# A change to a kernel

A Trainium2 kernel in raw Bass. Each change is traced through the code before it is run; then its result is given, and at the end why.

## The inputs

From the reference program:

~~~python
D_MODEL = 1024
BATCH = 1
SEQ = 256
DEPTH = 1
MEM_LEN = 256
N_BRANCH = 3
MIX_W = D_MODEL // 2
CONV_K = 3
SB_HEADS = 8
SB_HEAD_DIM = MIX_W // SB_HEADS
SB_BLOCK = 128
RET_HEADS = 4
RET_HEAD_DIM = MIX_W // RET_HEADS
RET_CHUNK = 128
XA_HEADS = 4
XA_HEAD_DIM = D_MODEL // XA_HEADS
D_FF = 4 * D_MODEL
ROPE_BASE = 10000.0
EPS = 1e-6
SPLIT_POINTS = tuple(MIX_W * i for i in range(1, 11))
IN_COLS = 10 * MIX_W + N_BRANCH * D_MODEL
DEPTH_2 = 2
N_A_LAYERS = DEPTH_2 // 2
N_B_LAYERS = DEPTH_2 - N_A_LAYERS
DN_ALPHA = (2 * DEPTH_2) ** 0.25
DN_BETA = (8 * DEPTH_2) ** -0.25
SSD_EXPAND = 2
SSD_D_INNER = SSD_EXPAND * D_MODEL
SSD_HEAD_DIM = 64
SSD_N_HEADS = SSD_D_INNER // SSD_HEAD_DIM
SSD_N_GROUPS = 8
SSD_HEADS_PER_GROUP = SSD_N_HEADS // SSD_N_GROUPS
SSD_D_STATE = 128
SSD_CONV = 4
SSD_CHUNK = 128
SSD_GN = SSD_N_GROUPS * SSD_D_STATE
SSD_CONV_DIM = SSD_D_INNER + 2 * SSD_GN
SSD_IN_DIM = 2 * SSD_D_INNER + 2 * SSD_GN + SSD_N_HEADS
SSD_DT_MIN = 0.001
def setup_inputs(seed=0):
    out = dict(first_inputs(seed))
    for name, value in second_inputs(seed + 1).items():
        if name != "x":
            out[name + "_2"] = value
    return out
def setup_inputs(seed=0):
    import zlib
    import numpy as np
    out = dict(_drawn_inputs(seed))
    spreads = {}
    factors = {'b_gate': 8.0,
     'conv_b': 5.17,
     'ret_norm_g': 8.0,
     'norm_xa_g': 8.0,
     'norm_mem_g': 8.0,
     'norm_mlp_g': 3.18,
     'ssd_conv_b_2': 5.761,
     'ssd_D_2': 3.034,
     'ssd_norm_g_2': 7.69,
     'kv_norm_g_2': 8.0,
     'q_norm_g_2': 8.0,
     'ffn_conv_b_2': 6.644}
    for name, (base, spread) in spreads.items():
        noise = np.random.default_rng([zlib.crc32(name.encode()), seed]).standard_normal(out[name].shape)
        drawn = base * np.exp(spread * noise) if base else spread * noise
        out[name] = __import__('jax').numpy.asarray(drawn.astype(out[name].dtype))
    for name, factor in factors.items():
        out[name] = (out[name] * factor).astype(out[name].dtype)
    return out
~~~

## The kernel

This version passes the check below. Parts that the changes do not touch are left out, as marked.

~~~python
import math
from contextlib import ExitStack
import concourse.bass as bass
import numpy as np
from concourse import mybir
F32 = mybir.dt.float32
F32R = mybir.dt.float32r
I32 = mybir.dt.int32
ALU = mybir.AluOpType
ACT = mybir.ActivationFunctionType
AX_X = mybir.AxisListType.X
P = 128
T = 256
NT = T // P
D = 1024
KD = D // P
MIX = D // 2
SB_HEADS, SB_DIM = 8, 64
RET_HEADS, RET_DIM = 4, 128
XA_HEADS, XA_DIM = 4, 256
D_FF = 4 * D
INNER = 2 * D
SSD_HEADS, SSD_P, SSD_GROUPS = 32, 64, 8
XBC = INNER + 2 * SSD_GROUPS * P
MLA_HEADS, NOPE, ROPE = 8, 128, 64
Q_RANK, KV_RANK = 384, 256
FFN = 2816
FFN_TILES = FFN // P
ALPHA = 4 ** 0.25
# ... lines 30 to 39 stand in the diff
    for h in range(SSD_HEADS):
        steps.append(("head", h))
        if h % 8 == 2 and h > 8:
            steps += [("none", 0), ("norm", h // 8 - 1)]
        if h % 8 == 3 and h > 8:
            steps += [("none", 0), ("yT", h // 8 - 1)]
    steps.append(("tail", SSD_HEADS))
# ... lines 47 to 53 stand in the diff
    c = np.zeros((P, C_END), np.float32)
    c[:, C_IDENT:C_TRI] = np.eye(P)
# ... lines 56 to 63 stand in the diff
    a[:, A_M3:A_D3] = np.concatenate([strict, np.ones((P, P)), strict], 1)
    gamma = np.log1p(-np.exp2(-5.0 - np.arange(RET_HEADS)))
    for h in range(RET_HEADS):
        rel = np.arange(T)[None, :] - i[:, None]
        decay = np.where(rel >= 0, np.exp(np.maximum(rel, 0) * gamma[h]), 0.0) * RET_DIM ** -0.5
        a[:, A_D3 + h * TRI:A_D3 + (h + 1) * TRI] = np.concatenate([decay, decay[:, :P]], 1)
    half = RET_DIM // 2
# ... lines 71 to 80 left out
        self.units, self.at = [], {}
        self.drains, self.fills = [0] * 8, [0] * 8
        self.use = {}
        self.turn, self.summed = 0, 0
    def unit(self, key, w, k0, kt, c0, n):
        assert key not in self.at, key
        self.at[key] = len(self.units)
        self.units.append((w.rearrange("(k p) n -> p k n", p=P)[:, k0:k0 + kt, c0:c0 + n], kt, n))
    def gemm(self, key, unit, bank=None):
        if bank is None:
            bank, self.turn = self.turn, (self.turn + 1) % 4
        assert key not in self.use, key
        self.use[key] = (bank, self.drains[bank], ("unit", self.at[unit]))
        self.drains[bank] += 1
    def small(self, key, bank):
        assert key not in self.use, key
        self.use[key] = (bank, self.drains[bank], ("fill", self.fills[bank]))
# ... lines 98 to 100 left out
        assert key not in self.use, key
        self.use[key] = (bank, self.drains[bank], (signal, value))
# ... lines 103 to 176 left out
    def quad(name, weights, kchunks, banks):
        for k in range(kchunks):
            for c in range(2):
                p.unit((name, k, c), weights, 4 * k, 4, 512 * c, 512)
        p.sums(name, [(name, kchunks - 1, c) for c in range(2)], banks)
# ... lines 182 to 206 left out
    def mlp_up(g):
        p.unit(("up", g), w["w_up"][0], 0, KD, 256 * g, 256)
        p.gemm(("up", g), ("up", g), g % 3)
    def mlp_down(g):
        p.unit(("down", g), w["w_down"][0], 2 * g, 2, 0, D)
# ... lines 212 to 260 left out
        up, down = w["ffn_up_2"][layer], w["ffn_down_2"][layer]
# ... lines 262 to 311 left out
def build(nc, w, out):
    plan_ = plan(w)
    use, at, units = plan_.use, plan_.at, plan_.units
    ctx = ExitStack()
    with ctx:
        def sb(name, shape, dt=F32):
            return ctx.enter_context(nc.sbuf_tensor(name, shape, dt))
        def sem(name):
            return ctx.enter_context(nc.semaphore(name))
        with ExitStack() as landing:
            raw = [landing.enter_context(nc.sbuf_tensor(f"raw{i}", [P, UNIT], F32)) for i in range(SLOTS)]
        wlo = [sb(f"wlo{i}", [P, UNIT], F32R) for i in range(SLOTS)]
        whi = [sb(f"whi{i}", [P, UNIT], F32R) for i in range(SLOTS)]
# ... lines 325 to 331 stand in the diff
        rows = sb("rows", [P, 4, D])
        xn = sb("xn", [P, NT, D])
# ... lines 334 to 348 stand in the diff
            n = int(np.prod(shape))
            assert off + n <= ARENA, (off, n)
# ... lines 351 to 354 left out
        ident, tri, mask3, invf = cst[:, C_IDENT:C_TRI], cst[:, C_TRI:C_MASK], cst[:, C_MASK:C_BIG], cst[:, C_INVF:C_END]
# ... lines 356 to 374 left out
        pvraw = room(S0, 5, P)
        memN = room(8320, NT, D)
        h1N = room(6272, NT, D)
        hN = room(10368, NT, D)
# ... lines 379 to 384 left out
        bcT, xsN, szN = room(0, 16, T), room(4096, NT, INNER), room(8192, NT, INNER)
# ... lines 386 to 389 left out
        dec = [room(14336 + TRI * b, TRI) for b in range(3)] + [crow[:, :]]
# ... lines 391 to 398 left out
        bank = [ctx.enter_context(nc.psum_tensor(f"bank{i}", [P, 512], F32)) for i in range(8)]
        landed = [sem(f"landed{i}") for i in range(SLOTS)]
        hi_split, lo_split = sem("hi_split"), sem("lo_split")
        unit_used = sem("unit_used")
        bank_summed = sem("bank_summed")
        filled = [sem(f"filled{i}") for i in range(8)]
        drained = [sem(f"drained{i}") for i in range(8)]
        x_in = [sem(f"x_in{t}") for t in range(NT)]
        ident_in = sem("ident_in")
        cst_in, cst_a_in, pv_in = sem("cst_in"), sem("cst_a_in"), sem("pv_in")
        mem_in, small_in, pos_in = sem("mem_in"), sem("small_in"), sem("pos_in")
        row_in = [sem(f"row_in{s}") for s in range(4)]
        act_step, dve_step = sem("act_step"), sem("dve_step")
        pool_step = sem("pool_step")
        x_hi = sem("x_hi")
# ... lines 414 to 426 stand in the diff
        def view(buf, kt, n):
            return buf[:, 0:kt * n].rearrange("p (k n) -> p k n", k=kt)
        def wait_bank(eng, key):
            b, _, (kind, n) = use[key]
            if kind == "unit":
                eng.wait_ge(unit_used, n + 1)
            elif kind == "fill":
                eng.wait_ge(filled[b], n + 1)
            else:
                eng.wait_ge({"sb_av": sb_av, "ssd_y": ssd_y, "m_o": m_o, "bank_summed": bank_summed}[kind], n)
            return bank[b]
        def wait_drained(eng, key):
            b, n, _ = use[key]
            eng.wait_ge(drained[b], n + 1)
# ... lines 441 to 449 left out
        def _(sp):
            x_tiles = w["x"][0].rearrange("(t p) n -> p t n", p=P)
            sp.dma_start(xn[:, 0, :], x_tiles[:, 0, :]).then_inc(x_in[0], 16)
            for u, (src, kt, n) in enumerate(units):
                if u >= SLOTS:
                    sp.wait_ge(unit_used, u - SLOTS + 1)
                sp.dma_start(view(raw[u % SLOTS], kt, n), src).then_inc(landed[u % SLOTS], 16)
# ... lines 457 to 463 stand in the diff
        def _(pool):
            def row(slot, vector, n=D):
                dst = rows[:, slot:slot + n // D, :].rearrange("p s n -> p (s n)")
                pool.dma_start(dst, vector.partition_broadcast(P)).then_inc(row_in[slot], 16)
            powers = [0]
            def rsqrt_tiles():
                for t in range(NT):
                    powers[0] += 1
                    pool.wait_ge(ms_ready, powers[0])
                    nc.gpsimd.tensor_tensor(rstd[:, t:t + 1], ms[:, t:t + 1], mhalf[:, t:t + 1], ALU.pow).then_inc(rstd_ready, 1)
            def rsqrt(n, first=0):
# ... lines 475 to 477 left out
                nc.gpsimd.tensor_tensor(rstd[:, c], ms[:, c], mhalf[:, c], ALU.pow).then_inc(rstd_ready, 1)
            def after_norm(n):
                pool.wait_ge(normed, 4 * (n + 1))
# ... lines 481 to 483 left out
            rsqrt_tiles()
            blocks = [(0, 0, w["ssd_conv_w_2"].rearrange("a j (c p) -> (a j c) p", p=P)),
                      (3, 8, w["ffn_conv_b_2"].rearrange("a (c p) -> (a c) p", p=P)),
# ... lines 487 to 493 stand in the diff
            for blk, r0, src in blocks:
                pool.dma_start(pvraw[r0:r0 + src.shape[0], blk, :], src).then_inc(pv_in, 16)
            pos = w["positions_2"][0].rearrange("(t p o) -> p t o", p=P, o=1)
            for t in range(NT):
                pool.dma_start(pos_i[:, t:t + 1], pos[:, t, :]).then_inc(pos_in, 16)
# ... lines 499 to 505 stand in the diff
            pool.dma_start(row_ret, w["ret_norm_g"][0].partition_broadcast(P)).then_inc(small_in, 16)
            rsqrt(8)
# ... lines 508 to 511 left out
            after_norm(0)
            row(0, w["final_g"])
            rsqrt_tiles()
# ... lines 515 to 535 stand in the diff
            rsqrt(2, 2)
            rsqrt_tiles()
            rsqrt_tiles()
        @block.scalar
        def _(act):
            A = nc.scalar.activation
            steps, parts, nxt = [0], [0], [0]
            def mark(ins):
                ins.then_inc(act_step, 1)
                steps[0] += 1
            def chain(ins):
                mark(ins)
                act.wait_ge(act_step, steps[0])
            def split(u):
                _, kt, n = units[u]
# ... lines 551 to 556 left out
            def part(dst, src):
                A(dst, src, ACT.Copy).then_inc(x_hi, 1)
                parts[0] += 1
            def part_bank(dst, key, n=2):
                part(dst, pair(wait_bank(act, key), n))
            def copy_bank(dst, key, src):
                b = wait_bank(act, key)
                A(dst, src(b), ACT.Copy).then_inc(drained[use[key][0]], 1)
            def xT_parts(name, dst):
                for j in range(4):
                    part_bank(dst[:, 2 * j:2 * j + 2, :], (name, j))
            act.dma_start(xn[:, 1, :], w["x"][0].rearrange("(t p) n -> p t n", p=P)[:, 1, :]).then_inc(x_in[1], 16)
            act.dma_start(ident, w["constants"][:, C_IDENT:C_TRI]).then_inc(ident_in, 16)
# ... lines 570 to 572 left out
            for name, dst in (("sq", sqT), ("sk", skT)):
                for j in range(2):
                    hi()
# ... lines 576 to 582 stand in the diff
            A(identr[:, :], ident, ACT.Copy).then_inc(cst_r, 1)
            A(bigr[:, :], cst[:, C_BIG:C_INVF], ACT.Copy).then_inc(cst_r, 1)
            act.wait_ge(sin_arg, 2)
            A(sinm[:, :, :], sinm[:, :, :], ACT.Sin).then_inc(sin_done, 1)
            A(cosm[:, :, :], cosm[:, :, :], ACT.Sin).then_inc(sin_done, 1)
# ... lines 588 to 662 left out
            for k in range(XA_HEADS + 3):
# ... lines 664 to 666 left out
                if 1 <= k <= XA_HEADS:
# ... lines 668 to 670 left out
                    for t in range(NT):
                        e = A(xp[i % 2][:, t, :], b[:, T * t:T * t + T], ACT.Exp, bias=nmx[:, i % 2, t:t + 1],
                              scale=XA_DIM ** -0.5, accum_out=rsum[:, i % 2, t:t + 1])
                    e.then_inc(drained[use[("xs", i)][0]], 1)
                if 2 <= k <= XA_HEADS + 1:
                    copy_bank(xpT[k % 2], ("xp", k - 2), pair)
                if k >= 3:
# ... lines 678 to 684 stand in the diff
                A(up_r[g % 3], pair(b), ACT.Relu).then_inc(drained[g % 3], 1)
                wait_drained(act, key)
                A(up_s[g % 3], up_r[g % 3], ACT.Square).then_inc(up_sq, 1)
                act.wait_ge(up_sq, g + 1)
                A(r_hi[:, 2 * (g % 3):2 * (g % 3) + 2, :], up_s[g % 3], ACT.Copy).then_inc(x_hi, 1)
# ... lines 690 to 708 left out
            for m in range(16):
# ... lines 710 to 717 left out
                for ct in range(2):
                    A(scv[m % 2][:, ct, :], b[:, T * ct:T * ct + T], ACT.Identity, scale=pv[:, 96 + tile + ct:97 + tile + ct],
                      bias=pv[:, 520 + tile + ct:521 + tile + ct])
                A(spad[m % 2][:, :, 3:3 + T], pair(b), ACT.Copy).then_inc(drained[use[key][0]], 1)
                if m == 0:
                    wait_drained(act, "dt")
                    chain(A(dtv[:, :, :], dtb[:, :, :], ACT.Abs))
                    chain(A(dtv[:, :, :], dtv[:, :, :], ACT.Exp, scale=-1.0))
                    A(dtv[:, :, :], dtv[:, :, :], ACT.Ln, bias=1.0).then_inc(dt_log, 1)
                    act.wait_ge(small_in, 96)
# ... lines 728 to 734 stand in the diff
            xs_copy(6)
            nc.scalar.preload_act_table_set("exp_and_others")
            for u in range(SSD_UNITS):
# ... lines 738 to 756 stand in the diff
                            tile = 4 * (h % 2) + 2 * j
                            if h >= 2:
                                act.wait_ge(unit_used, at[("so", h - 2, 1)] + 1)
# ... lines 760 to 762 left out
            def ffn_first(layer, g, x):
# ... lines 764 to 768 left out
                for ct in range(2):
                    tile = FFN_TILES * x + 2 * g + ct
                    wcol, bcol = 128 + 132 * layer + 88 + tile, 392 + 44 * layer + tile
                    A(fcv[p_][x][:, ct, :], b[:, T * ct:T * ct + T], ACT.Identity, scale=pv[:, wcol:wcol + 1],
                      bias=pv[:, bcol:bcol + 1])
# ... lines 774 to 846 left out
        def _(dve):
            V = nc.vector
            steps, parts, nxt, powers = [0], [0], [0], [0]
            def mark(ins):
                ins.then_inc(dve_step, 1)
                steps[0] += 1
            def chain(ins):
                mark(ins)
                dve.wait_ge(dve_step, steps[0])
# ... lines 856 to 865 left out
            def part(dst_lo, src, dst_hi):
                parts[0] += 1
                dve.wait_ge(x_hi, parts[0])
                return V.tensor_tensor(dst_lo, src, dst_hi.bitcast(F32), ALU.subtract)
# ... lines 870 to 872 left out
            def xT_parts(name, lo_, hi_):
                for j in range(4):
                    part_bank(lo_, hi_, (name, j), slice(2 * j, 2 * j + 2))
            def done(key):
                return drained[use[key][0]]
# ... lines 878 to 882 left out
            def inverse(n, eps, rms, first=0):
                dve.wait_ge(dve_step, steps[0])
                c = slice(first, first + n)
                if rms:
                    chain(V.tensor_tensor(msq[:, c], mv[:, c, 0], mv[:, c, 0], ALU.mult))
                    V.scalar_tensor_tensor(ms[:, c], msq[:, c], eps, mv[:, c, 1], ALU.add, ALU.add).then_inc(ms_ready, 1)
                else:
                    V.tensor_scalar(ms[:, c], mv[:, c, 1], eps, None, ALU.add).then_inc(ms_ready, 1)
                powers[0] += 1
                return powers[0]
            def wait_inverse(k):
                dve.wait_ge(rstd_ready, k)
            halves = (slice(0, 512), slice(512, D))
            def tile_inverse(t, eps, rms):
                dve.wait_ge(dve_step, steps[0])
                m, v = mv[:, t, 0:1], mv[:, t, 1:2]
                if rms:
                    chain(V.tensor_tensor(msq[:, t:t + 1], m, m, ALU.mult))
                    V.scalar_tensor_tensor(ms[:, t:t + 1], msq[:, t:t + 1], eps, v, ALU.add, ALU.add).then_inc(ms_ready, 1)
                else:
                    V.tensor_scalar(ms[:, t:t + 1], v, eps, None, ALU.add).then_inc(ms_ready, 1)
# ... lines 904 to 907 left out
            def rms_out(dst, src, slot, uses, last=NT - 1):
                dve.wait_ge(row_in[slot], 16 * uses)
                for t in range(NT):
                    wait_inverse(powers[0] - (NT - 1) + t)
# ... lines 912 to 925 stand in the diff
                    wait_drained(dve, key)
                    mark(V.bn_stats(bn[:, t, c, :], x_))
                    if c == 1:
                        dve.wait_ge(dve_step, steps[0])
                        mark(V.bn_aggr(mv[:, t, :], bn[:, t, 0:2, :]))
                        tile_inverse(t, eps, rms)
                        if after_tile is not None and t == 0:
                            after_tile()
            def layer_norm(name, gain, bias, alpha=ALPHA):
                def scale(t):
                    mark(V.scalar_tensor_tensor(xn[:, t, :], xn[:, t, :], mv[:, t, 0:1], rows[:, gain[0], :], ALU.subtract, ALU.mult))
                dve.wait_ge(row_in[gain[0]], 16 * gain[1])
                dve.wait_ge(row_in[bias[0]], 16 * bias[1])
                residual(name, LN_EPS, False, alpha, lambda: scale(0))
                for t in range(NT):
                    if t:
                        scale(t)
                    wait_inverse(powers[0] - (NT - 1) + t)
                    dve.wait_ge(dve_step, steps[0])
                    for c in halves:
                        V.scalar_tensor_tensor(xn[:, t, c], xn[:, t, c], rstd[:, t:t + 1], rows[:, bias[0], c], ALU.mult, ALU.add)\
                            .then_inc(normed, 1)
# ... lines 948 to 1118 left out
            for k in range(XA_HEADS + 3):
# ... lines 1120 to 1130 left out
                        V.tensor_scalar(xp[i % 2][:, t, :], xp[i % 2][:, t, :], rinv[:, i % 2, t:t + 1], None, ALU.mult)\
                            .then_inc(xa_p, 1)
                if k >= 3:
# ... lines 1134 to 1143 stand in the diff
                dve.wait_ge(x_hi, mlp_parts + g + 1)
                V.tensor_tensor(r_lo[:, s, :], up_s[g % 3], r_hi[:, s, :].bitcast(F32), ALU.subtract).then_inc(up_lo, 1)
            for g in range(2):
                lo()
                mlp_part(g)
            lo()
            for g in range(2, MLP_GROUPS):
                lo()
# ... lines 1152 to 1164 stand in the diff
                key = ("bc", m) if m < 8 else ("xc", m - 8)
# ... lines 1166 to 1184 stand in the diff
                        y = scv[m % 2][:, ct, :]
                        ins = V.scalar_tensor_tensor(y, spad[m % 2][:, ct, tap:tap + T], pv[:, 32 * tap + tile + ct:32 * tap + tile + ct + 1],
                                                     y, ALU.mult, ALU.add)
                        if tap:
                            mark(ins)
                    if tap:
                        dve.wait_ge(dve_step, steps[0])
                ins.then_inc(s_conv, 1)
                if m == 0:
                    b = wait_bank(dve, "dt")
                    V.tensor_tensor(dtb[:, :, :], b[:, 0:2 * SSD_HEADS].rearrange("p (t h) -> p t h", t=NT),
                                    row_dt[:, :].unsqueeze(1).to_broadcast([P, NT, SSD_HEADS]), ALU.add).then_inc(done("dt"), 1)
# ... lines 1197 to 1220 left out
            def gate(q):
                for t in range(NT):
                    y = yN[q % 2][:, t, :]
                    wait_drained(dve, ("y", q, t))
                    wait_drained(dve, ("zz", q, t))
                    mark(V.tensor_tensor(y, y, szN[:, t, MIX * q:MIX * q + MIX], ALU.mult))
            def group_stats(q):
                dve.wait_ge(dve_step, steps[0])
                groups = [(2 * t + g, yN[q % 2][:, t, 256 * g:256 * g + 256]) for t in range(NT) for g in range(2)]
                for i, y in groups:
                    mark(V.bn_stats(bn[:, i, 0, :], y))
# ... lines 1232 to 1238 stand in the diff
                gains = rows[:, 2:4, :].rearrange("p s n -> p (s n)")
                for t in range(NT):
# ... lines 1241 to 1245 left out
            prepare(0)
            for u in range(SSD_UNITS):
# ... lines 1248 to 1253 stand in the diff
                            add_sums(q - 1)
                        wait_drained(dve, ("row", h))
                        b = wait_bank(dve, ("CB", h // 4))
                        V.tensor_tensor(dec[h % 4], dec[h % 4], b[:, 0:TRI], ALU.mult)\
                            .then_inc(done(("CB", h // 4)) if h % 4 == 3 else s_w, 1)
# ... lines 1259 to 1275 left out
            def ffn_taps(layer, g, x):
                key = ("fu", layer, g, x)
                wait_drained(dve, key)
                for tap in (1, 0):
                    for ct in range(2):
# ... lines 1281 to 1283 left out
                        ins = V.scalar_tensor_tensor(y, fpad[g % 2][x][:, ct, tap:tap + T], pv[:, wcol:wcol + 1], y, ALU.mult, ALU.add)
# ... lines 1285 to 1353 left out
            for a in range(4):
# ... lines 1355 to 1357 left out
                cs = [c_[:, :, :].unsqueeze(2).to_broadcast([P, NT, 2, 32]) for c_ in (cosm, sinm)]
# ... lines 1359 to 1366 left out
            scale = (NOPE + ROPE) ** -0.5
            blocks = (slice(0, P), slice(P, TRI))
            for k in range(MLA_HEADS + 3):
                if k < MLA_HEADS:
                    b = wait_bank(dve, ("ms", k))
                    V.scalar_tensor_tensor(mss[k % 2], b[:, 0:TRI], scale, mask3, ALU.mult, ALU.add).then_inc(done(("ms", k)), 1)
# ... lines 1373 to 1382 left out
                if k >= 4 and k % 2 == 0:
                    j = (k - 4) // 2
# ... lines 1385 to 1391 stand in the diff
            ffn(1)
            layer_norm(lambda c, t: ("ffn", 1, c, t), (1, 4), (2, 4))
        @block.tensor
        def _(pe):
            M = nc.tensor.matmul
            halves_normed = [0]
            def claim(key):
                b, n, _ = use[key]
                if n:
                    pe.wait_ge(drained[b], n)
                return bank[b]
            def fill(key):
                return filled[use[key][0]]
            def three(o, a_hi, a_lo, b_hi, b_lo, start, stop_):
                M(o, a_hi, b_hi, start=start, stop=False)
                M(o, a_hi, b_lo, start=False, stop=False)
                return M(o, a_lo, b_hi, start=False, stop=stop_)
            def weights(u):
                _, kt, n = units[u]
                pe.wait_ge(lo_split, u + 1)
                return view(whi[u % SLOTS], kt, n), view(wlo[u % SLOTS], kt, n), kt, n
            def b_unit(u, x_hi_, x_lo_, outs, tile0=0, ready=None):
                w_hi, w_lo, kt, n = weights(u)
                for c in range(n // P):
                    if c % 2 == 0:
                        b = outs(c // 2)
                    o = b[:, T * (c % 2):T * (c % 2) + T]
                    for k in range(kt):
                        if ready is not None and c == 0:
                            ready(tile0 + k)
                        cs = slice(P * c, P * c + P)
                        last = three(o, w_hi[:, k, cs], w_lo[:, k, cs], x_hi_[:, tile0 + k, :], x_lo_[:, tile0 + k, :], k == 0, k == kt - 1)
                last.then_inc(unit_used, 1)
# ... lines 1425 to 1449 left out
            def transpose_x(name, src):
                for t in range(NT):
                    for j in range(4):
                        if j % 2 == 0:
                            halves_normed[0] += 1
                            pe.wait_ge(normed, halves_normed[0])
                        b = claim((name, j)) if t == 0 else bank[use[(name, j)][0]]
                        for ct in range(2):
                            k = 2 * j + ct
                            last = nc.tensor.transpose(b[:, T * ct + P * t:T * ct + P * t + P], src[:, t, P * k:P * k + P], ident)
                        if t == 1:
                            last.then_inc(fill((name, j)), 1)
# ... lines 1462 to 1464 left out
            def xT_ready(name):
                def ready(tile):
                    if tile % 2 == 0:
                        wait_drained(pe, (name, tile // 2))
                return ready
            def one(key):
                return lambda j: claim(key)
            pe.wait_ge(ident_in, 16)
            transpose_x("h1", h1N)
            for name in ("sq", "sk"):
# ... lines 1475 to 1488 stand in the diff
            pe.wait_ge(cst_a_in, 16)
            for k in range(14):
# ... lines 1491 to 1494 left out
                if k < SB_HEADS:
# ... lines 1496 to 1498 left out
                    M(b[:, T:TRI], skT[r, hd, P:T], sqT[r, hd, P:T], start=True, stop=True).then_inc(fill(("z", k)), 1)
# ... lines 1500 to 1504 left out
                if 2 <= k <= SB_HEADS + 1:
# ... lines 1506 to 1512 left out
                    cs = slice(SB_DIM * i, SB_DIM * i + SB_DIM)
# ... lines 1514 to 1580 left out
            def quad(name, kchunks, x_hi_, x_lo_, tile_of, ready):
                banks = [[claim((name, c, t)) for t in range(NT)] for c in range(2)]
                for k in range(kchunks):
                    ready(k)
                    for c in range(2):
                        a_unit(at[(name, k, c)], x_hi_, x_lo_, tile_of(k), banks[c], k == 0, k == kchunks - 1, (k, c) == (kchunks - 1, 1))
# ... lines 1587 to 1596 left out
            for k in range(XA_HEADS + 3):
# ... lines 1598 to 1616 left out
                if k >= 3:
# ... lines 1618 to 1624 left out
                    for e in range(2):
                        for mt in range(2):
                            c = XA_DIM * i + P * e
                            last = M(b[:, T * e:T * e + T], vN[:, mt, c:c + P], xpT[i % 2][:, mt, :], start=mt == 0, stop=mt == 1)
                    last.then_inc(fill(("xo", i)), 1)
# ... lines 1630 to 1645 stand in the diff
            transpose_x("h4", xn)
            for j in range(8):
                b_unit(at[("bc", j)], h_hi, h_lo, one(("bc", j)), ready=None if j else xT_ready("h4"))
                if j == 0:
                    w_hi, w_lo, kt, n = weights(at["dt"])
# ... lines 1651 to 1655 left out
                    last.then_inc(unit_used, 1)
                if j == 4:
# ... lines 1658 to 1660 left out
                    for t in range(NT):
                        last = M(b[:, SSD_HEADS * t:SSD_HEADS * (t + 1)], tri, dta[:, t, :], start=True, stop=True)
                    last.then_inc(fill("cum"), 1)
                if j == 6:
# ... lines 1665 to 1671 stand in the diff
                b = claim(("xsN", j))
                for t in range(NT):
                    for ct in range(2):
                        last = nc.tensor.transpose(b[:, T * t + P * ct:T * t + P * ct + P], sxT[j % 2][:, ct, P * t:P * t + P], ident)
                last.then_inc(fill(("xsN", j)), 1)
            for j in range(8):
                b_unit(at[("xc", j)], h_hi, h_lo, one(("xc", j)))
# ... lines 1679 to 1692 stand in the diff
                    M(b[:, 0:T], bcT[:, g, 0:P], bcT[:, 8 + g, :], start=True, stop=True)
                    M(b[:, T:TRI], bcT[:, g, P:T], bcT[:, 8 + g, P:T], start=True, stop=True).then_inc(fill(("CB", g)), 1)
            def ssd_y_of(h):
                wait_w(pe, h)
                cs, xs = slice(SSD_P * (h % 8), SSD_P * (h % 8) + SSD_P), slice(SSD_P * h, SSD_P * h + SSD_P)
# ... lines 1698 to 1854 left out
~~~

## The check

Each version is built for the chip and then run in the instruction-level simulator with its race detector on. The run must end, and the outputs must be finite and agree with the reference within bounds. A version can fail by a data race, a semaphore race, a deadlock, NaN or inf, wrong values, a read of memory that it has not written, or a refusal by the build. The simulator fills memory that was never written with NaN and refuses most reads of bytes that still belong to an earlier tile. The race detector takes semaphore waits and drains, with what follows from them, as order. Queue order serves between TensorE's matmuls and transposes, except in the row-tile case below; on another engine it does not order a compute instruction's write after an earlier compute instruction's read, whatever the distance. It also counts as data races, when nothing orders them, two engines on one PSUM bank and 32-partition quadrant, reads included; two matmuls from different row tiles of one tiling mode into one bank and quadrant; and two Pool instructions in which different Q7 cores both read or both write the same 16 partitions, the cores being counted from each operand's start partition. A wait on an engine's compute instruction covers its earlier compute instructions. Most reads of SBUF or PSUM bytes last written under another tensor's name are refused, padding included.

## Change 1, to the kernel above

~~~diff
--- before.py
+++ after.py
@@ -30,10 +30,10 @@
 RMS_EPS, LN_EPS = 1e-6, 1e-5
 TRI = 3 * P
 SLOTS = 4
+G_MLP = 552
 UNIT = 2048
 MLP_GROUPS = D_FF // 256
 FFN_GROUPS = FFN // 256
-BIG = -(2.0 ** 100)
 SSD_UNITS, SSD_PER_UNIT = 16, 4
 def ssd_steps():
     steps = [("none", 0)] * SSD_PER_UNIT
@@ -47,7 +47,8 @@
     steps += [("none", 0)] * (SSD_PER_UNIT * (SSD_UNITS - 2) - 1 - len(steps)) + [("yT", 3)]
     return steps + [("none", 0)] * (SSD_PER_UNIT * 2)
 SSD_STEPS = ssd_steps()
-C_IDENT, C_TRI, C_MASK, C_BIG, C_INVF, C_END = 0, 128, 256, 640, 1024, 1056
+BIG = -(2.0 ** 100)
+C_IDENT, C_TRI, C_MASK, C_BIG, C_INVF, C_END = 0, 128, 256, 640, 768, 800
 A_M3, A_D3, A_COS, A_SIN, A_NEGU, A_NEG1, A_END = 0, 384, 1920, 2176, 2432, 2560, 2688
 def constants():
     i = np.arange(P)
@@ -56,8 +57,7 @@
     c[:, C_TRI:C_MASK] = i[:, None] <= i[None, :]
     hide = np.where(i[None, :] <= i[:, None], 0.0, -3e38)
     c[:, C_MASK:C_BIG] = np.concatenate([hide, np.zeros((P, P)), hide], 1)
-    big = np.where(i[:, None] <= i[None, :], 0.0, BIG)
-    c[:, C_BIG:C_INVF] = np.concatenate([big, np.zeros((P, P)), big], 1)
+    c[:, C_BIG:C_INVF] = np.where(i[:, None] <= i[None, :], 0.0, BIG)
     c[:, C_INVF:] = np.float32(1) / np.float32(10000.0) ** (np.arange(0, ROPE, 2, dtype=np.float32) / np.float32(ROPE))
     a = np.zeros((P, A_END), np.float32)
     strict = (i[:, None] < i[None, :]).astype(np.float32)
@@ -325,7 +325,8 @@
         h_hi, h_lo = sb("h_hi", [P, KD, T], F32R), sb("h_lo", [P, KD, T], F32R)
         r_hi, r_lo = sb("r_hi", [P, KD, T], F32R), sb("r_lo", [P, KD, T], F32R)
         cst = sb("cst", [P, C_END])
-        identr, bigr = sb("identr", [P, P], F32R), sb("bigr", [P, TRI], F32R)
+        identr, bigr = sb("identr", [P, P], F32R), sb("bigr", [P, P], F32R)
+        pick = sb("pick", [2 * SSD_HEADS, SSD_HEADS], F32R)
         pv = sb("pv", [P, 5 * P])
         row_dt, row_alog, row_d = sb("row_dt", [P, SSD_HEADS]), sb("row_alog", [P, SSD_HEADS]), sb("row_d", [P, SSD_HEADS])
         row_kv, row_q = sb("row_kv", [P, KV_RANK]), sb("row_q", [P, Q_RANK])
@@ -334,15 +335,16 @@
         bn = sb("bn", [P, 8, 2, 6])
         mv = sb("mv", [P, 8, 2])
         msq, ms, rstd, mhalf = (sb(n, [P, 8]) for n in ("msq", "ms", "rstd", "mhalf"))
+        inv_ms = sb("inv_ms", [P, NT])
         nmx, rsum, rinv = (sb(n, [P, 2, 2]) for n in ("nmx", "rsum", "rinv"))
         ang, turns = sb("ang", [P, NT, 32]), sb("turns", [P, NT, 32])
         pos_i, pos_f = sb("pos_i", [P, NT], I32), sb("pos_f", [P, NT])
         cosm, sinm = sb("cosm", [P, NT, 32]), sb("sinm", [P, NT, 32])
         dtv, dta, dtb = (sb(n, [P, NT, SSD_HEADS]) for n in ("dtv", "dta", "dtb"))
-        negcum = sb("negcum", [P, NT, SSD_HEADS])
+        negcum = sb("negcum", [P, NT, 2, SSD_HEADS])
         expa = sb("expa", [P, SSD_HEADS])
         crow = sb("crow", [P, TRI])
-        crow_hi, crow_lo = sb("crow_hi", [P, TRI], F32R), sb("crow_lo", [P, TRI], F32R)
+        crow2 = sb("crow2", [2 * SSD_HEADS, TRI], F32R)
         ARENA = 15500
         arena = sb("arena", [P, ARENA])
         def room(off, *shape):
@@ -414,13 +416,14 @@
         conv_lo, merged_lo, up_lo, f_lo, f_tap = (sem(n) for n in ("conv_lo", "merged_lo", "up_lo", "f_lo", "f_tap"))
         ms_ready, rstd_ready = sem("ms_ready"), sem("rstd_ready")
         normed = sem("normed")
-        cst_r = sem("cst_r")
+        cst_r, pick_ready = sem("cst_r"), sem("pick_ready")
         sb_ln, sb_l_ready, sb_exp, sb_a_ready, sb_av = (sem(n) for n in ("sb_ln", "sb_l_ready", "sb_exp", "sb_a_ready", "sb_av"))
         q_rot, rg_sig, ret_out, merged_done = (sem(n) for n in ("q_rot", "rg_sig", "ret_out", "merged_done"))
         xa_max, xa_p, up_sq = sem("xa_max"), sem("xa_p"), sem("up_sq")
         f_conv, f_silu, f_prod = (sem(n) for n in ("f_conv", "f_silu", "f_prod"))
         dt_log, dta_ready, cum_row = sem("dt_log"), sem("dta_ready"), sem("cum_row")
         s_conv, s_silu, xdt_ready, s_w, ssd_y, y_done = (sem(n) for n in ("s_conv", "s_silu", "xdt_ready", "s_w", "ssd_y", "y_done"))
+        z_tanh = sem("z_tanh")
         lat_ready, q_roped, m_max, m_exp, m_p, m_o = (sem(n) for n in ("lat_ready", "q_roped", "m_max", "m_exp", "m_p", "m_o"))
         sin_arg, sin_done, stored = (sem(n) for n in ("sin_arg", "sin_done", "stored"))
         block = ctx.enter_context(nc.Block())
@@ -457,7 +460,7 @@
             out_tiles = out[0].rearrange("(t p) n -> p t n", p=P)
             for t in range(NT):
                 for c in range(2):
-                    sp.wait_ge(normed, 4 * 8 + 2 * t + c + 1)
+                    sp.wait_ge(normed, 4 * 7 + 2 * t + c + 1)
                     sp.dma_start(out_tiles[:, t, 512 * c:512 * c + 512], xn[:, t, 512 * c:512 * c + 512]).then_inc(stored, 16)
             sp.wait_ge(stored, 64)
         @block.gpsimd
@@ -487,7 +490,8 @@
                       (4, 0, w["b_gate"].rearrange("a n (c p) -> (a n c) p", p=P)),
                       (4, 24, w["conv_w"].rearrange("a j (c p) -> (a j c) p", p=P)),
                       (4, 36, w["conv_b"].rearrange("a (c p) -> (a c) p", p=P)),
-                      (4, 40, w["ssd_conv_b_2"].rearrange("a (c p) -> (a c) p", p=P))]
+                      (4, 40, w["ssd_conv_b_2"].rearrange("a (c p) -> (a c) p", p=P)),
+                      (4, 72, w["norm_mlp_g"].rearrange("a (c p) -> (a c) p", p=P))]
             ffn_w = w["ffn_conv_w_2"].rearrange("a j (c p) -> (a j c) p", p=P)
             blocks += [(1, 0, ffn_w[0:P, :]), (2, 0, ffn_w[P:2 * P, :]), (3, 0, ffn_w[2 * P:264, :])]
             pool.dma_start(cst[:, C_TRI:], w["constants"][:, C_TRI:]).then_inc(cst_in, 16)
@@ -499,7 +503,6 @@
             pool.dma_start(ca, w["constants_mixers"]).then_inc(cst_a_in, 16)
             row(1, w["norm_mem_g"][0])
             row(2, w["norm_xa_g"][0])
-            row(3, w["norm_mlp_g"][0])
             for dst, src in ((row_dt, w["ssd_dt_bias_2"][0]), (row_alog, w["ssd_A_log_2"][0]), (row_d, w["ssd_D_2"][0]),
                              (row_kv, w["kv_norm_g_2"]), (row_q, w["q_norm_g_2"][0])):
                 pool.dma_start(dst[:, :], src.partition_broadcast(P)).then_inc(small_in, 16)
@@ -515,21 +518,20 @@
             after_norm(1)
             row(1, w["ln_mix_g_2"][0])
             rsqrt_tiles()
-            rsqrt_tiles()
+            after_norm(2)
+            row(2, w["ssd_norm_g_2"][0], INNER)
             after_norm(3)
-            row(2, w["ssd_norm_g_2"][0], INNER)
-            after_norm(4)
             row(0, w["ln_mix_b_2"][0])
             for _ in range(4):
                 rsqrt(4)
             rsqrt_tiles()
-            after_norm(5)
+            after_norm(4)
             row(1, w["ln_ffn_g_2"][0])
             row(2, w["ln_ffn_b_2"][0])
             row(3, w["ln_mix_g_2"][1])
             row(0, w["ln_mix_b_2"][1])
             rsqrt_tiles()
-            after_norm(6)
+            after_norm(5)
             row(1, w["ln_ffn_g_2"][1])
             row(2, w["ln_ffn_b_2"][1])
             rsqrt(2)
@@ -576,7 +578,7 @@
                     copy_bank(dst[:, 2 * j:2 * j + 2, :], (name, j), pair)
                     if (name, j) == ("sk", 1):
                         copy_bank(pv[:, 0:3 * P], "pv0", lambda b: b[:, 0:3 * P])
-                        copy_bank(pv[:, 3 * P:3 * P + 168], "pv1", lambda b: b[:, 0:168])
+                        copy_bank(pv[:, 3 * P:3 * P + 176], "pv1", lambda b: b[:, 0:176])
             hi()
             act.wait_ge(cst_in, 16)
             act.wait_ge(ident_in, 16)
@@ -678,7 +680,12 @@
                     part_bank(h_hi[:, 2 * (k - 3):2 * (k - 3) + 2, :], ("xo", k - 3))
             for _ in range(4):
                 hi()
-            xT_parts("h3", h_hi)
+            for j in range(4):
+                b = wait_bank(act, ("h3", j))
+                for ct in range(2):
+                    k = 2 * j + ct
+                    A(h_hi[:, k, :], b[:, T * ct:T * ct + T], ACT.Copy, scale=pv[:, G_MLP + k:G_MLP + k + 1]).then_inc(x_hi, 1)
+                    parts[0] += 1
             def mlp_group(g):
                 key = ("up", g)
                 b = wait_bank(act, key)
@@ -728,7 +735,7 @@
                     A(expa[:, :], row_alog[:, :], ACT.Exp).then_inc(dt_log, 1)
                 if m == 7:
                     act.wait_ge(cum_row, 1)
-                    part(crow_hi[:, :], crow[:, :])
+                    part(crow2[:, :], crow[0:2 * SSD_HEADS, :])
                 if m >= 10:
                     xs_copy(m - 10)
             ssd_silu(15)
@@ -738,19 +745,17 @@
                 for n, (what, h) in enumerate(SSD_STEPS[SSD_PER_UNIT * u:SSD_PER_UNIT * (u + 1)]):
                     if n == 1:
                         if u in (2, 4, 6, 8):
-                            nc.scalar.preload_act_table_set("silu_and_others")
                             for t in range(NT):
                                 key, c = ("zz", u // 2 - 1, t), MIX * (u // 2 - 1)
                                 b = wait_bank(act, key)
-                                A(szN[:, t, c:c + MIX], b[:, :], ACT.Silu).then_inc(drained[use[key][0]], 1)
-                            nc.scalar.preload_act_table_set("exp_and_others")
+                                A(szN[:, t, c:c + MIX], b[:, :], ACT.Tanh, scale=0.5).then_inc(z_tanh, 1)
                         hi()
                     if what == "head":
                         b = wait_bank(act, ("row", h))
                         if h >= 4:
                             act.wait_ge(ssd_y, h - 3)
-                        A(dec[h % 4][:, 0:T], b[:, 0:T], ACT.Exp, bias=negcum[:, 0, h:h + 1])
-                        A(dec[h % 4][:, T:TRI], b[:, T:TRI], ACT.Exp, bias=negcum[:, 1, h:h + 1])\
+                        A(dec[h % 4][:, 0:T], b[:, 0:T], ACT.Exp, bias=negcum[:, 0, 0, h:h + 1])
+                        A(dec[h % 4][:, T:TRI], b[:, T:TRI], ACT.Exp, bias=negcum[:, 1, 0, h:h + 1])\
                             .then_inc(drained[use[("row", h)][0]], 1)
                     if what == "yT":
                         for j in range(2):
@@ -912,14 +917,16 @@
                     for c in halves:
                         V.scalar_tensor_tensor(dst[:, t, c], src[:, t, c], rstd[:, t:t + 1], rows[:, slot, c], ALU.mult, ALU.mult)\
                             .then_inc(normed, 1)
-            def residual(name, eps, rms, alpha=None, after_tile=None):
+            def residual(name, eps, rms, alpha=None, after_tile=None, scale=None):
                 wide = use[name(0, 0)][2][0] == "bank_summed"
                 order = [(c, t) for t in range(NT) for c in range(2)] if wide else [(c, t) for c in range(2) for t in range(NT)]
                 for n, (c, t) in enumerate(order):
                     key = name(c, t)
                     b = wait_bank(dve, key)
                     x_ = xn[:, t, halves[c]]
-                    if alpha is None:
+                    if scale is not None:
+                        V.scalar_tensor_tensor(x_, b[:, :], scale[:, t:t + 1], x_, ALU.mult, ALU.add).then_inc(done(key), 1)
+                    elif alpha is None:
                         V.tensor_tensor(x_, x_, b[:, :], ALU.add).then_inc(done(key), 1)
                     else:
                         V.scalar_tensor_tensor(x_, x_, alpha, b[:, :], ALU.mult, ALU.add).then_inc(done(key), 1)
@@ -1134,10 +1141,40 @@
                     part_bank(h_lo, h_hi, ("xo", k - 3), slice(2 * (k - 3), 2 * (k - 3) + 2))
             for _ in range(3):
                 lo()
-            residual(lambda c, t: ("wxo", c, t), RMS_EPS, True)
-            rms_out(hN, xn, 3, 1)
-            xT_parts("h3", h_lo, h_hi)
+            def xa_sum(c):
+                for t in range(NT):
+                    key, x_ = ("wxo", c, t), xn[:, t, halves[c]]
+                    b = wait_bank(dve, key)
+                    V.tensor_tensor(x_, x_, b[:, :], ALU.add).then_inc(done(key), 1)
+            def xa_stats(c):
+                for t in range(NT):
+                    wait_drained(dve, ("wxo", c, t))
+                    mark(V.bn_stats(bn[:, t, c, :], xn[:, t, halves[c]]))
+            def raw_parts(j):
+                b = wait_bank(dve, ("h3", j))
+                parts[0] += 2
+                dve.wait_ge(x_hi, parts[0])
+                for ct in range(2):
+                    k = 2 * j + ct
+                    ins = V.scalar_tensor_tensor(h_lo[:, k, :], b[:, T * ct:T * ct + T], pv[:, G_MLP + k:G_MLP + k + 1],
+                                                 h_hi[:, k, :].bitcast(F32), ALU.mult, ALU.subtract)
+                ins.then_inc(done(("h3", j)), 1)
+            xa_sum(0)
+            raw_parts(0)
+            raw_parts(1)
+            xa_sum(1)
+            xa_stats(0)
+            raw_parts(2)
+            raw_parts(3)
             lo()
+            xa_stats(1)
+            dve.wait_ge(dve_step, steps[0])
+            for t in range(NT):
+                mark(V.bn_aggr(mv[:, t, :], bn[:, t, 0:2, :]))
+            dve.wait_ge(dve_step, steps[0])
+            chain(V.tensor_tensor(msq[:, 0:NT], mv[:, 0:NT, 0], mv[:, 0:NT, 0], ALU.mult))
+            chain(V.scalar_tensor_tensor(ms[:, 0:NT], msq[:, 0:NT], RMS_EPS, mv[:, 0:NT, 1], ALU.add, ALU.add))
+            chain(V.reciprocal(inv_ms[:, :], ms[:, 0:NT]))
             mlp_parts = parts[0]
             def mlp_part(g):
                 s = slice(2 * (g % 3), 2 * (g % 3) + 2)
@@ -1152,13 +1189,16 @@
                 mlp_part(g)
                 lo()
             parts[0] += MLP_GROUPS
-            residual(lambda c, t: ("mlp", c, t), RMS_EPS, True)
+            residual(lambda c, t: ("mlp", c, t), RMS_EPS, True, scale=inv_ms)
             rms_out(xn, xn, 0, 2)
             xT_parts("h4", h_lo, h_hi)
             lo()
             for b in range(2):
                 mark(V.memset(spad[b][:, :, 0:3], 0.0))
-            chain(V.memset(crow[:, :], 0.0))
+            H = SSD_HEADS
+            dve.wait_ge(ident_in, 16)
+            V.tensor_tensor(pick[:, :], ident[0:2 * H, 0:H], ident[0:2 * H, H:2 * H], ALU.add).then_inc(pick_ready, 1)
+            dve.wait_ge(dve_step, steps[0])
             lo()
             for m in range(16):
                 lo()
@@ -1166,19 +1206,21 @@
                 tile = 16 + 2 * m if m < 8 else 2 * (m - 8)
                 if m == 5:
                     b = wait_bank(dve, "cum")
-                    V.tensor_scalar(negcum[:, :, :], b[:, 0:2 * SSD_HEADS].rearrange("p (t h) -> p t h", t=NT), -1.0, None, ALU.mult)\
+                    sums = b[:, 0:2 * SSD_HEADS].rearrange("p (t h) -> p t h", t=NT)
+                    V.tensor_scalar(negcum[:, :, :, :], sums.unsqueeze(2).to_broadcast([P, NT, 2, SSD_HEADS]), -1.0, None, ALU.mult)\
                         .then_inc(done("cum"), 1)
                 if m == 7:
                     b = wait_bank(dve, "cumT")
-                    H = SSD_HEADS
-                    mark(V.tensor_scalar(crow[0:H, 0:P], b[0:H, 0:P], -1.0, None, ALU.mult))
-                    V.tensor_scalar(crow[0:H, 2 * P:TRI], b[0:H, P:2 * P], -1.0, None, ALU.mult).then_inc(done("cumT"), 1)
+                    H2 = 2 * SSD_HEADS
+                    mark(V.tensor_scalar(crow[0:H2, 0:P], b[0:H2, 0:P], -1.0, None, ALU.mult))
+                    V.tensor_scalar(crow[0:H2, 2 * P:TRI], b[0:H2, P:2 * P], -1.0, None, ALU.mult).then_inc(done("cumT"), 1)
                     dve.wait_ge(dve_step, steps[0])
                     wait_drained(dve, "cumT")
-                    V.tensor_scalar(crow[0:H, P:2 * P], crow[0:H, 2 * P:TRI], crow[0:H, P - 1:P], None, ALU.add).then_inc(cum_row, 1)
+                    V.tensor_scalar(crow[0:H2, P:2 * P], crow[0:H2, 2 * P:TRI], crow[0:H2, P - 1:P], None, ALU.add).then_inc(cum_row, 1)
                 if m == 8:
                     dve.wait_ge(cum_row, 1)
-                    part(crow_lo[:, :], crow[:, :], crow_hi[:, :]).then_inc(cum_row, 1)
+                    low = slice(SSD_HEADS, 2 * SSD_HEADS)
+                    part(crow2[low, :], crow[low, :], crow2[low, :]).then_inc(cum_row, 1)
                 wait_drained(dve, key)
                 for tap in (2, 1, 0):
                     for ct in range(2):
@@ -1232,7 +1274,7 @@
                 dve.wait_ge(dve_step, steps[0])
                 for i, y in groups:
                     mark(V.bn_aggr(mv[:, i, :], bn[:, i, 0:1, :]))
-                return inverse(4, LN_EPS, True)
+                return inverse(4, 4 * LN_EPS, True)
             def group_norm(q, k):
                 dve.wait_ge(row_in[2], 32)
                 wait_inverse(k)
@@ -1248,6 +1290,12 @@
                 for n, (what, h) in enumerate(SSD_STEPS[SSD_PER_UNIT * u:SSD_PER_UNIT * (u + 1)]):
                     if n == 3 and u < SSD_UNITS - 1:
                         lo()
+                    if n == 2 and u in (2, 4, 6, 8):
+                        for t in range(NT):
+                            key, c = ("zz", u // 2 - 1, t), MIX * (u // 2 - 1)
+                            dve.wait_ge(z_tanh, u - 2 + t + 1)
+                            s = szN[:, t, c:c + MIX]
+                            V.scalar_tensor_tensor(s, s, 1.0, bank[use[key][0]][:, :], ALU.add, ALU.mult).then_inc(done(key), 1)
                     q = h // 8
                     if what == "head":
                         if h > 8 and h % 8 == 1:
@@ -1385,7 +1433,7 @@
                     part_bank(h_lo, h_hi, ("mo", j), slice(2 * j, 2 * j + 2))
             for _ in range(3):
                 lo()
-            layer_norm(lambda c, t: ("ao", c, t), (3, 2), (0, 4))
+            layer_norm(lambda c, t: ("ao", c, t), (3, 1), (0, 4))
             ffn_pads()
             xT_parts("h7", h_lo, h_hi)
             lo()
@@ -1475,14 +1523,14 @@
                 for j in range(2):
                     b_unit(at[(name, j)], h_hi, h_lo, one((name, j)), ready=xT_ready("h1") if (name, j) == ("sq", 0) else None)
                     if (name, j) == ("sk", 1):
-                        pe.wait_ge(pv_in, 144)
+                        pe.wait_ge(pv_in, 160)
                         b = claim("pv0")
                         for blk in range(3):
                             last = nc.tensor.transpose(b[:, P * blk:P * blk + P], pvraw[:, blk, :], ident)
                         last.then_inc(fill("pv0"), 1)
                         b = claim("pv1")
                         nc.tensor.transpose(b[:, 0:96], pvraw[0:96, 3, :], ident[0:96, 0:96])
-                        nc.tensor.transpose(b[:, 96:168], pvraw[0:72, 4, :], ident[0:72, 0:72]).then_inc(fill("pv1"), 1)
+                        nc.tensor.transpose(b[:, 96:176], pvraw[0:80, 4, :], ident[0:80, 0:80]).then_inc(fill("pv1"), 1)
             banks = [claim(("sv", t)) for t in range(NT)]
             for k in range(2):
                 a_unit(at[("sv", k)], h_hi, h_lo, 4 * k, banks, k == 0, k == 1)
@@ -1630,16 +1678,54 @@
             def xo_ready(k):
                 wait_drained(pe, ("xo", 2 * k))
                 wait_drained(pe, ("xo", 2 * k + 1))
-            quad("wxo", 2, h_hi, h_lo, lambda k: 4 * k, xo_ready)
-            transpose_x("h3", hN)
-            mlp_banks = [[claim(("mlp", c, t)) for t in range(NT)] for c in range(2)]
+            h3_banks = []
+            def raw_transpose(c, t):
+                wait_drained(pe, ("wxo", c, t))
+                if t == 0:
+                    h3_banks[2 * c:] = [claim(("h3", 2 * c)), claim(("h3", 2 * c + 1))]
+                for j in (2 * c, 2 * c + 1):
+                    for ct in range(2):
+                        k = 2 * j + ct
+                        last = nc.tensor.transpose(h3_banks[j][:, T * ct + P * t:T * ct + P * t + P], xn[:, t, P * k:P * k + P], ident)
+                    if t == 1:
+                        last.then_inc(fill(("h3", j)), 1)
+            def first_half_raw(n):
+                if n in (1, 2):
+                    raw_transpose(0, n - 1)
+            wxo = [[claim(("wxo", c, t)) for t in range(NT)] for c in range(2)]
+            for k in range(2):
+                xo_ready(k)
+                for c in range(2):
+                    a_unit(at[("wxo", k, c)], h_hi, h_lo, 4 * k, wxo[c], k == 0, k == 1, (k, c) == (1, 1),
+                           between=first_half_raw if (k, c) == (1, 1) else None)
+            raw_transpose(1, 0)
+            def mlp_first():
+                w_hi, w_lo, kt, n = weights(at[("up", 0)])
+                b = claim(("up", 0))
+                for half in range(2):
+                    for c in range(2):
+                        for k in range(4 * half, 4 * half + 4):
+                            if c == 0 and k % 2 == 0:
+                                wait_drained(pe, ("h3", k // 2))
+                            cs = slice(P * c, P * c + P)
+                            last = three(b[:, T * c:T * c + T], w_hi[:, k, cs], w_lo[:, k, cs], h_hi[:, k, :], h_lo[:, k, :],
+                                         (c, k) == (0, 0), (c, k) == (1, kt - 1))
+                        if (half, c) == (0, 0):
+                            raw_transpose(1, 1)
+                last.then_inc(unit_used, 1)
             def mlp_up(g):
-                b_unit(at[("up", g)], h_hi, h_lo, one(("up", g)), ready=xT_ready("h3") if g == 0 else None)
+                if g == 0:
+                    mlp_first()
+                else:
+                    b_unit(at[("up", g)], h_hi, h_lo, one(("up", g)))
             def mlp_down(g):
                 pe.wait_ge(up_lo, g + 1)
                 wide_unit(at[("down", g)], r_hi, r_lo, 2 * (g % 3), mlp_banks, g == 0, g == MLP_GROUPS - 1, g == MLP_GROUPS - 1)
             mlp_up(0)
-            for g in range(1, MLP_GROUPS):
+            mlp_up(1)
+            mlp_banks = [[claim(("mlp", c, t)) for t in range(NT)] for c in range(2)]
+            mlp_down(0)
+            for g in range(2, MLP_GROUPS):
                 mlp_up(g)
                 mlp_down(g - 1)
             mlp_down(MLP_GROUPS - 1)
@@ -1665,7 +1751,7 @@
                     wait_drained(pe, "cum")
                     b = claim("cumT")
                     for t in range(NT):
-                        last = nc.tensor.transpose(b[0:SSD_HEADS, P * t:P * t + P], negcum[:, t, :], ident)
+                        last = nc.tensor.transpose(b[0:2 * SSD_HEADS, P * t:P * t + P], negcum[:, t, :, :].rearrange("p a h -> p (a h)"), ident)
                     last.then_inc(fill("cumT"), 1)
             def xs_transpose(j):
                 pe.wait_ge(s_silu, 9 + j)
@@ -1679,14 +1765,15 @@
                 if j >= 1:
                     xs_transpose(j - 1)
             pe.wait_ge(cst_r, 2)
+            pe.wait_ge(pick_ready, 1)
             pe.wait_ge(cum_row, 2)
             y_banks, so_banks = [], []
             def ssd_row(h):
                 b = claim(("row", h))
-                pick = identr[:, h:h + 1].to_broadcast([P, P])
-                M(b[:, 0:TRI], pick, crow_hi[:, :], start=True, stop=False)
-                M(b[:, 0:TRI], pick, crow_lo[:, :], start=False, stop=False)
-                M(b[:, 0:TRI], identr[:, :], bigr[:, :], start=False, stop=True).then_inc(fill(("row", h)), 1)
+                diagonal = b[:, 0:2 * T].rearrange("p (a t) -> p a t", a=2)[:, :, 0:P]
+                M(b[:, 0:TRI], pick[:, h:h + 1].to_broadcast([2 * SSD_HEADS, P]), crow2[:, :], start=True, stop=False)
+                M(diagonal, identr[:, :], bigr[:, :].unsqueeze(1).to_broadcast([P, 2, P]), start=False, stop=True)\
+                    .then_inc(fill(("row", h)), 1)
                 if h % 4 == 0:
                     g = h // 4
                     b = claim(("CB", g))
~~~

### Trace

1. Hunks in order.
   - Constants: `C_BIG` shrinks to one 128-wide block, `C_END` becomes 800, `G_MLP = 552`.
   - Buffers: `bigr` [P,P], `pick` [64,32], `crow2` [64,384], `inv_ms`, `negcum` [P,2,2,32]; `crow_hi` and `crow_lo` go.
   - Semaphores: `pick_ready`, `z_tanh`.
   - SP: output waits drop to 4*7.
   - Pool: a tenth pv DMA; `row(3, norm_mlp_g)` and one `rsqrt_tiles` go; norm indices are renumbered.
   - ACT: 176 pv columns, scaled "h3" parts, `crow2` part, Tanh for zz, new `negcum` indices.
   - DVE: `residual` gets `scale`; xa sums, stats and raw parts are split; `pick`; doubled cum rows; 4*eps; a second zz step; (3, 1).
   - PE: raw "h3" transposes inside and after wxo, `mlp_first`, later `mlp_banks`, 64-row cumT, two-matmul `ssd_row`.

2. Do the constants fit? `C_BIG:C_INVF` is 640:768, 128 wide, and INVF is 768:800, 32 = ROPE/2. `BIG` is now defined before `constants()`. Space falls: 3072 bytes of crow parts become 1536, and `cst` and `bigr` lose 1024 each, against 256 for `negcum`, 128 for `pick` and a few for `inv_ms`. The sum needs nothing more.

3. pv rows. Block 4 holds b_gate 0..23, conv_w 24..35, conv_b 36..39, ssd_conv_b 40..71 and now norm_mlp 72..79, so all 80 rows read by `pvraw[0:80, 4, :]` are written. The new row 72 lands at 384 + 96 + 72 = 552 = `G_MLP`. The copy reaches 560 of 640. The wait moves from 144 to 160 for one more DMA of 16.

4. Norm counts. The old order implied by rows and waits is h1, mem, xa, mlp, final, then four layer norms: 9, last wait base 4*8. Without mlp there are 8, base 4*7. The removed `transpose_x("h3")` also took four steps of `halves_normed`, so h4 still waits for the right values. Pool loses one `rsqrt_tiles`, and DVE no longer bumps `powers` or `ms_ready` for h3. These agree.

5. Row slots. `row(2, ssd_norm_g, INNER)` fills slots 2 and 3 after `after_norm(2)`, when the xa norm has finished with slot 2; slot 3 has no earlier reader now. `row_in[2]` still reaches 32 before `group_norm`. Slot 0 is rewritten after `after_norm(3)`, the final norm that reads it. `row_in[3]` gets its first 16 from ln_mix_g[1], so (3, 1) is right; slots 0, 1 and 2 still reach 4 uses.

6. Is the algebra of the MLP right? The gain is per feature, which is per partition after transpose, so `scale=pv[...]` applies it. The inverse rms is per token and positive; relu then square turns it into 1/ms, and the down product is linear. `residual` computes bank * `inv_ms[:, t:t+1]` + x. `ms` is mean² + eps + variance, then reciprocal. Correct. One operand is PSUM and one SBUF, which VectorE permits.

7. xa on DVE: `bn_aggr` follows a wait on `dve_step` that covers all four `bn_stats`; the following ops are chained. Does writing `ms` race with Pool's earlier read? The xa norm waited on `rstd_ready`, raised by that Pool instruction. `xa_stats` waits on each sum's drain. Ordered.

8. h3 banks. ACT increments `x_hi` twice per j; DVE adds 2 to `parts` and waits before touching the bank, so ACT and DVE never read it together. `done` comes once, on the second product. Four j give 8 on both sides, so `mlp_parts` is aligned.

9. Does the early h3 write overwrite `h_hi` under wxo? Unit (1,1) reads tiles 4..7. During it only transposes for c=0 run, and their parts write tiles 0..3. Those were read by units (0,0) and (0,1), issued before the transposes whose increments ACT awaits; matmuls complete in order. Tiles 4..7 are written only after `raw_transpose(1, 1)`, which follows (1,1). No overlap.

10. Cycle check. Inside (1,1), PE waits for wxo (0,t), drained by `xa_sum(0)`. The plan gives c=0 the unit (wxo,1,0) in `p.sums`, finished earlier. DVE must first pass three `lo()`. Could one need unit (1,1)? The body of `lo` and the exact lead are left out. With 32 mlp units and 1+2+1+28 = 32 `lo` calls from the one after `raw_parts(3)`, the lead is constant; the 3-then-1 pattern fits one unit ahead, reusing the slot of wxo 0. Then `up` 0 is already split when `mlp_first` calls `weights`, and `raw_transpose(1, 1)` is reached before `raw_parts(2)`. ACT's fourth `hi()` may need (1,1), but (1,1) needs nothing from ACT's h3 work. A lead of zero would hang, and that is not shown.

11. `claim(("up", 0))` precedes `raw_transpose(1, 1)`. up 0 is on bank 0. If h3 j=0 or 1 sits there, it drains in `raw_parts(0)` or (1), before `raw_transpose(1, 0)` can even pass its wait on `xa_sum(1)`. The plan lines with h3's banks, and the body of `a_unit` with `between`, are left out.

12. `mlp_first` flags. Only (c,k) = (0,0) starts, clearing the bank's bits; c=1, k=0 finds its columns clear and overwrites, as the Trainium skill on PSUM states for groups in disjoint columns. A second start at half 1 would have been harmful, but there is none. Tiles 4..7 wait for h3 2 and 3. Unit order stays up0, up1, down0, up2, down1. Moving `mlp_banks` behind up1 delays a claim.

13. Cum rows. `sums.unsqueeze(2)` broadcasts to [P,2,2,32]; the transpose gives 64 rows, row h equal to row h+32. `crow[0:64]` is written in 0:128, 256:384, then 128:256, so losing the memset leaves no unread gap; rows 64 up are first touched as `dec[3]`. ACT writes all 64 rows of `crow2` as high parts; after `x_hi`, DVE replaces rows 32..63 with the remainder, both inputs starting at partition 32. PE waits `cum_row` 2, which covers both.

14. `pick[p,h]` is 1 for p = h and h + 32, so one K=64 product gives high plus low. It is written after `ident_in` and awaited through `pick_ready`. The mask matmul writes columns 0:128 and 256:384, matching the old zero middle block. The middle columns never receive a stop of their own; the Trainium skill says `last_mm` has no observable effect on hardware. The shapes [P,2,P] agree on both sides. The 64-row matmul begins at row 0, so no second tile of that mode enters the bank.

15. Gate. Silu(z) = z(1 + tanh(z/2))/2, so `szN` is doubled; the norm with 4*eps cancels it. Waits: u=2 gives 1, 2; u=4 gives 3, 4; u=8 gives 7, 8. Each DVE read of the bank follows ACT's. At n=1 of u = 2, 4, 6, 8 the steps are heads 5, 11, 17, 21, whose decay already needs ACT past its tanh; so the wait at n=2 adds no cycle. `gate(0)` comes after head 9 and waits for the zz drain, now raised by DVE's own product. Tanh lies in `exp_and_others`, so removing the preloads is safe.

16. Weighing. No fault follows from the printed lines. The riskiest new access is the h3 part written into `h_hi` during wxo (1,1), closed by tile ranges 0..3 against 4..7 and by `last.then_inc(fill(("h3", j)), 1)`. What remains open is a hang from hidden unit lead or bank choice. The forecast is a pass.

Verdict before the run: it passes the check (chance of passing: 77 in 100).

### Result

The version passed the check. It also gave the right result on a Trainium2 chip.

## Why change 1 passed

A near version failed with a data race:

~~~text
PsumBankConflict: PSUM bank conflict (core 0): DVE READ(bank4) and the earlier Activation READ(bank4) both use PSUM bank 4, partitions 0-31, and nothing orders them: the earlier instruction is Activation instruction #197 and engine DVE is only synchronized with Activation instructions through #196.
Prior Instruction I-949 : ACT Activation out=[dt.float32r@h_hi_set+256:[[2048, 128], [1, 256]]] in=[dt.float32@bank4_set+256:[[512, 128], [1, 256]], 0, dt.float32@pv_set+553:[[640, 128], [1, 1]], 0] func=ActivationFunctionType.Copy  update:S[x_hi]++1
[cut]
~~~

From that version to this one:

~~~diff
--- before.py
+++ after.py
@@ -1153,8 +1153,8 @@
             def raw_parts(j):
                 b = wait_bank(dve, ("h3", j))
+                parts[0] += 2
+                dve.wait_ge(x_hi, parts[0])
                 for ct in range(2):
                     k = 2 * j + ct
-                    parts[0] += 1
-                    dve.wait_ge(x_hi, parts[0])
                     ins = V.scalar_tensor_tensor(h_lo[:, k, :], b[:, T * ct:T * ct + T], pv[:, G_MLP + k:G_MLP + k + 1],
                                                  h_hi[:, k, :].bitcast(F32), ALU.mult, ALU.subtract)
@@ -1434,5 +1434,5 @@
             for _ in range(3):
                 lo()
-            layer_norm(lambda c, t: ("ao", c, t), (3, 2), (0, 4))
+            layer_norm(lambda c, t: ("ao", c, t), (3, 1), (0, 4))
             ffn_pads()
             xT_parts("h7", h_lo, h_hi)
@@ -1709,5 +1709,6 @@
                                 wait_drained(pe, ("h3", k // 2))
                             cs = slice(P * c, P * c + P)
-                            last = three(b[:, T * c:T * c + T], w_hi[:, k, cs], w_lo[:, k, cs], h_hi[:, k, :], h_lo[:, k, :], k == 0, k == kt - 1)
+                            last = three(b[:, T * c:T * c + T], w_hi[:, k, cs], w_lo[:, k, cs], h_hi[:, k, :], h_lo[:, k, :],
+                                         (c, k) == (0, 0), (c, k) == (1, kt - 1))
                         if (half, c) == (0, 0):
                             raw_transpose(1, 1)
~~~

The place that the message reports is `raw_parts(j)`. For each j, ACT reads one "h3" bank twice: two `ACT.Copy` instructions, each adding one to `x_hi`. DVE then reads that same bank in its products.

`parts[0] += 2` followed by one `dve.wait_ge(x_hi, parts[0])` before the `ct` loop puts both ACT reads ahead of DVE's first.

The near version added one and waited inside the loop. Its first product waited only for the Copy of ct=0, so the Copy of ct=1 could still be reading. The message shows this: Activation #197 reads `bank4_set+256` with `pv_set+553` and writes `h_hi_set+256`, which is k=1 of j=0 (552 + 1). DVE is synchronized only through #196, likely the Copy for k=0. The DVE instruction has no printed id; it is likely the ct=0 product.

The two reads use different columns, but the rule goes by bank and 32-partition quadrant, reads included. The check's text and message state it, and the Trainium skill on PSUM reports the same collision on hardware, with wrong data for colliding readers. The near version on a chip: not run.

The trace in hindsight. Step 8 settled the reported race: two increments per j, and DVE waits for both before touching the bank. The other two differences from the near version, the (3, 1) count and the start flags of `mlp_first`, are not what the message reports; steps 5 and 12 cover them, and the pass rests on them too. 

Recounted: 160 = 10 DMAs of 16; 552 = 384 + 96 + 72; 32 `lo()` calls against 16 up and 16 down units; heads 5, 11, 17, 21 at step indices 9, 17, 25, 33.

Step 10 rested on the unseen `lo` and a guessed lead, step 11 on unseen plan lines and `a_unit`, and step 15's place for `gate(0)` on left-out lines. The pass settles the hang doubts of 10 and 11 for this program; the message also places "h3" j=0 on bank 4, not bank 0. Step 16 ranked the `h_hi` overlap above the shared bank read.

To carry over. When one engine's reads of a PSUM bank are split into several signalled instructions and a second engine reads that bank too, check that the second engine's first read waits for the last of them, even where the columns differ.
